# A change to a kernel

A Trainium2 kernel in Tile. Each change is traced through the code before it is run; then its result is given, and at the end why.

## The inputs

From the reference program:

~~~python
D_MODEL = 1024
BATCH = 1
SEQ = 1024
DEPTH = 1
CTX_LEN = 256
GRID_W = 64
N_MIXERS = 3
ALPHA = (2 * DEPTH) ** 0.25
BETA = (8 * DEPTH) ** -0.25
LN_EPS = 1e-6
RMS_EPS = 1e-6
N_MOD = 6
FFN_HIDDEN = -(-8 * D_MODEL // (3 * 256)) * 256
POOL_WINDOWS = (2, 4, 8, 16)
N_POOL_GROUPS = len(POOL_WINDOWS)
POOL_GROUP_DIM = D_MODEL // N_POOL_GROUPS
HGRN_HEAD_DIM = 128
HGRN_HEADS = D_MODEL // HGRN_HEAD_DIM
HGRN_CHUNK = 64
NA_HEAD_DIM = 64
NA_HEADS = D_MODEL // NA_HEAD_DIM
NA_ROWS = 8
NA_COLS = 16
NA_QBLOCK = 16
NA_KBAND = 32
N_POOL_LAYERS = len(range(0, DEPTH, N_MIXERS))
N_HGRN_LAYERS = len(range(1, DEPTH, N_MIXERS))
N_NA_LAYERS = len(range(2, DEPTH, N_MIXERS))
kernel_name = 'hybrid_pool_hgrn2_natten_dit_trunk'
_drawn_inputs = setup_inputs
def setup_inputs(seed: int = 0) -> dict:
    key = jax.random.key(seed)
    ks = jax.random.split(key, 20)
    D = D_MODEL
    F = FFN_HIDDEN
    GD = POOL_GROUP_DIM
    def nrm(k, shape, s):
        return jax.random.normal(k, shape, jnp.float32) * s
    return {
        'x': nrm(ks[0], (BATCH, SEQ, D), 1.0),
        'c': nrm(ks[1], (BATCH, D), 1.0),
        'ctx': nrm(ks[2], (BATCH, CTX_LEN, D), 1.0),
        'c_ctx': nrm(ks[3], (D,), 1.0),
        'mod_w': nrm(ks[4], (DEPTH, D, N_MOD * D), 0.5 * D ** -0.5),
        'mod_b': nrm(ks[5], (DEPTH, N_MOD * D), 0.02),
        'ln_g': 1.0 + nrm(ks[6], (DEPTH, 2, D), 0.02),
        'ln_b': nrm(ks[7], (DEPTH, 2, D), 0.02),
        'ffn_w_in': nrm(ks[8], (DEPTH, D, 2 * F), D ** -0.5),
        'ffn_w_out': nrm(ks[9], (DEPTH, F, D), BETA * F ** -0.5),
        'pool_w': nrm(ks[10], (N_POOL_LAYERS, N_POOL_GROUPS, GD, GD), BETA * GD ** -0.5),
        'pool_scale': 1.0 + nrm(ks[11], (N_POOL_LAYERS, D), 0.02),
        'hgrn_w_in': nrm(ks[12], (N_HGRN_LAYERS, D, 5 * D), D ** -0.5),
        'hgrn_lb_logits': 1.0 + nrm(ks[13], (2, DEPTH, D), 0.02),
        'hgrn_norm_w': 1.0 + nrm(ks[14], (N_HGRN_LAYERS, D), 0.02),
        'hgrn_w_out': nrm(ks[15], (N_HGRN_LAYERS, D, D), BETA * D ** -0.5),
        'na_w_qkv': nrm(ks[16], (N_NA_LAYERS, D, 3 * D), D ** -0.5),
        'na_rpb': nrm(ks[17], (N_NA_LAYERS, NA_HEADS, 2 * NA_ROWS - 1, 2 * NA_COLS - 1), 0.02),
        'na_w_out': nrm(ks[18], (N_NA_LAYERS, D, D), BETA * D ** -0.5),
    }
def setup_inputs(seed=0):
    import zlib
    import numpy as np
    out = dict(_drawn_inputs(seed))
    spreads = {}
    factors = {'mod_b': 4.471, 'pool_scale': 8.0}
    for name, (base, spread) in spreads.items():
        noise = np.random.default_rng([zlib.crc32(name.encode()), seed]).standard_normal(out[name].shape)
        drawn = base * np.exp(spread * noise) if base else spread * noise
        out[name] = __import__('jax').numpy.asarray(drawn.astype(out[name].dtype))
    for name, factor in factors.items():
        out[name] = (out[name] * factor).astype(out[name].dtype)
    return out
~~~

## The kernel

This version passes the check below. Lines that stand in the diff are not repeated here, as marked.

~~~python
from contextlib import ExitStack
import numpy as np
import concourse.bass as bass
import concourse.tile as tile
from concourse import mybir
from concourse._compat import with_exitstack
from concourse.masks import make_identity
F32 = mybir.dt.float32
F32R = mybir.dt.float32r
ACT = mybir.ActivationFunctionType
ALU = mybir.AluOpType
P = 128
D = 1024
T = 1024
F = 2816
KT = D // P
TT = T // P
NF = F // P
HALF = 512
# ... lines 20 to 31 stand in the diff
        m = np.zeros((T, T), np.float64)
        for i in t:
# ... lines 34 to 65 stand in the diff
        nc.tensor.matmul(ps, ll, rh, start=False, stop=last)
# ... lines 67 to 327 stand in the diff
    with tile.TileContext(nc) as tc:
        trunk_kernel(tc, *aps.values(), out)
    r = run_bass_kernel_spmd(nc, [{f"in_{k}": v for k, v in a.items()}], core_ids=[0])
    return r.results[0]["out_0"].reshape(1, T, D)
~~~

## The check

Each version is built for the chip and then run in the instruction-level simulator with its race detector on. The run must end, and the outputs must be finite and agree with the reference within bounds. A version can fail by a data race, a semaphore race, a deadlock, NaN or inf, wrong values, a read of memory that it has not written, or a refusal by the build. The simulator fills memory that was never written with NaN and refuses most reads of bytes that still belong to an earlier tile. Tile gives a tile its slot at its first write; tiles of one tag take their slots in the order in which the code first writes them, while other ready work may be reordered; a deadlock over slots is found when the kernel is built.

## Change 1, to the kernel above

~~~diff
--- before.py
+++ after.py
@@ -20,12 +20,16 @@
 ALPHA = 2.0**0.25
 LN_EPS = 1e-6
 WINDOWS = (2, 4, 8, 16)
-BAND = 144
+REACH = 8
+BAND = P + 2 * REACH
 SH1, SC1, G1, SH2, SC2, G2 = range(6)
-def pool_bands():
+ORDER = ((1, 2, 3, 4), (5, 6, 7, 0))
+N_CONST = 4 * BAND + 4 * 2 * REACH + 2 * 4
+def pool_constants():
     t = np.arange(T)
-    bands = np.zeros((P, 4, 3, BAND), np.float32)
-    sums = np.zeros((4, T), np.float32)
+    mid = np.zeros((P, 4, BAND), np.float32)
+    edge = np.zeros((P, 4, 2, REACH), np.float32)
+    sums = np.zeros((P, 2, 4), np.float32)
     for g, w in enumerate(WINDOWS):
         lo, hi = w // 2, w - 1 - w // 2
         start, end = np.clip(t - lo, 0, T), np.clip(t + hi + 1, 0, T)
@@ -34,32 +38,36 @@
             m[i, start[i] : end[i]] = 1.0 / (end[i] - start[i])
         m -= np.eye(T)
         m = m.astype(np.float32)
-        sums[g] = m.astype(np.float64).sum(1)
-        for kind, s in enumerate((0, 1, TT - 1)):
-            a, b = band_of(s)
-            bands[:, g, kind, : b - a] = m[a:b, s * P : (s + 1) * P].T
-    return bands, sums
-def band_of(s):
-    return max(0, s * P - 8), min(T, s * P + P + 8)
+        mid[:, g] = m[3 * P - REACH : 4 * P + REACH, 3 * P : 4 * P].T
+        edge[:, g, 0] = m[:REACH, :P].T
+        edge[:, g, 1] = m[T - REACH :, T - P :].T
+        s = m.astype(np.float64).sum(1)
+        sums[:, 0, g], sums[:, 1, g] = s[:P], s[T - P :]
+    return np.concatenate([q.reshape(P, -1) for q in (mid, edge, sums)], 1)
 @with_exitstack
 def trunk_kernel(ctx: ExitStack, tc: tile.TileContext, x, c, mod_w, mod_b, ln_g, ln_b, ffn_w_in, ffn_w_out,
-                 pool_w, pool_scale, bands, sums, out):
+                 pool_w, pool_scale, consts, out):
     nc = tc.nc
     keep = ctx.enter_context(tc.tile_pool(name="keep", bufs=1))
     ring = ctx.enter_context(tc.tile_pool(name="ring", bufs=1))
     psum = ctx.enter_context(tc.tile_pool(name="psum", bufs=4, space=bass.MemoryType.PSUM))
-    def kb4(tag, name, bufs, dt=F32, shape=(P, 1024)):
+    dram = ctx.enter_context(tc.tile_pool(name="dram", bufs=1, space=bass.MemoryType.DRAM))
+    def slot(tag, name, bufs, dt=F32, shape=(P, 1024)):
         return ring.tile(list(shape), dt, tag=tag, name=name, bufs=bufs)
     def stage(name, shape=(P, 1024)):
-        return kb4("stg", name, 4, F32, shape)
-    def row(name):
-        return kb4("row", name, 3)
-    def half_kb(name, dt=F32):
-        return ring.tile([P, HALF], dt, tag="tmp", name=name, bufs=4)
-    def bank_a(name):
-        return psum.tile([P, HALF], F32, tag="pa", name=name, bufs=4)
-    def bank_b(name):
-        return psum.tile([P, HALF], F32, tag="pb", name=name, bufs=4)
+        return slot("stg", name, 4, F32, shape)
+    def row(name, shape=(P, 1024)):
+        return slot("row", name, 3, F32, shape)
+    def half_row(name):
+        return slot("tmp", name, 4, F32, (P, HALF))
+    def wh_slot(name, dt=F32R, shape=(P, 4, 256)):
+        return slot("wh", name, 6, dt, shape)
+    def wl_slot(name, dt=F32R, shape=(P, 4, 256)):
+        return slot("wl", name, 6, dt, shape)
+    def bank(name, tag="pm"):
+        return psum.tile([P, HALF], F32, tag=tag, name=name, bufs=4)
+    def small(name, shape, bufs=1, tag=None):
+        return keep.tile(list(shape), F32, tag=tag or name, name=name, bufs=bufs)
     def mm3(ps, lh, ll, rh, rl, first, last):
         nc.tensor.matmul(ps, lh, rh, start=first, stop=False)
         nc.tensor.matmul(ps, lh, rl, start=False, stop=False)
@@ -67,261 +75,406 @@
     def split(hi, lo, src):
         nc.scalar.copy(hi, src)
         nc.vector.tensor_tensor(lo, src, hi.bitcast(F32), ALU.subtract)
-    rows = keep.tile([72, P], F32, tag="rows", name="rows")
+    rows = small("rows", (72, P))
     nc.sync.dma_start(rows[0:8, :], c[0].rearrange("(j p) -> j p", p=P))
     nc.sync.dma_start(rows[8:56, :], mod_b.rearrange("(j p) -> j p", p=P))
     nc.sync.dma_start(rows[56:64, :], ln_g[0].rearrange("(j p) -> j p", p=P))
     nc.sync.dma_start(rows[64:72, :], ln_b[0].rearrange("(j p) -> j p", p=P))
-    xr = keep.tile([P, TT, D], F32, tag="xr", name="xr")
-    xv = x.rearrange("(i p) d -> p i d", p=P)
-    band = [kb4("al", f"band{j}", 3, F32, (P, 2, 3, BAND)) for j in range(2)]
-    for j in range(2):
-        nc.sync.dma_start(band[j], bands[:, 2 * j : 2 * j + 2])
-    for i in range(0, TT, 2):
-        nc.sync.dma_start(xr[:, i : i + 2, :], xv[:, i : i + 2, :])
-    ident = keep.tile([P, P], F32, tag="ident", name="ident")
+    cst = small("consts", (P, N_CONST))
+    nc.sync.dma_start(cst, consts)
+    mid = cst[:, : 4 * BAND].rearrange("p (g t) -> p g t", g=4)
+    edge = cst[:, 4 * BAND : 4 * BAND + 8 * REACH].rearrange("p (g e t) -> p g e t", g=4, e=2)
+    row_sum = cst[:, 4 * BAND + 8 * REACH :].rearrange("p (e g) -> p e g", e=2)
+    xr = [slot(f"xr{i}", f"x{i}", 1) for i in range(TT)]
+    for i in range(TT):
+        nc.sync.dma_start(xr[i], x[i * P : (i + 1) * P, :])
+    def pool_w_raw(tiles):
+        for j, w in enumerate(tiles):
+            nc.sync.dma_start(w, pool_w[2 * j : 2 * j + 2].rearrange("g (k p) d -> p (g k) d", p=P))
+        return tiles
+    wp = pool_w_raw([wh_slot("wp0", F32), wl_slot("wp1", F32)])
+    ident = small("ident", (P, P))
     make_identity(nc, ident)
-    ones = keep.tile([P, P], F32, tag="ones", name="ones")
+    ones = small("ones", (P, P))
     nc.gpsimd.memset(ones, 1.0)
-    eps = keep.tile([P, 1], F32, tag="eps", name="eps")
+    eps = small("eps", (P, 1))
     nc.gpsimd.memset(eps, LN_EPS)
-    cols = keep.tile([P, 72], F32, tag="cols", name="cols")
-    ps = bank_b("ps_cols")
+    cols = small("cols", (P, 72))
+    ps = bank("ps_cols")
     nc.tensor.transpose(ps[:, :72], rows, ident[:72, :72])
     nc.vector.tensor_copy(cols, ps[:, :72])
-    s_col = keep.tile([P, KT], F32, tag="s_col", name="s_col")
+    s_col = small("s_col", (P, KT))
     nc.scalar.activation(s_col, cols[:, 0:8], ACT.Silu)
-    hh = keep.tile([P, KT, T], F32R, tag="hh", name="pt_hi")
-    hl = keep.tile([P, KT, T], F32R, tag="hl", name="pt_lo")
-    def pool_transposed(ct, half):
-        g = ct // 2
-        ps = bank_a(f"ps_pt{ct}_{half}")
-        h0, h1 = half * HALF, (half + 1) * HALF
-        todo = [s for s in range(TT) if band_of(s)[0] < h1 and band_of(s)[1] > h0]
-        for n, s in enumerate(todo):
-            a, b = band_of(s)
-            lo, hi = max(a, h0), min(b, h1)
-            kind = 0 if s == 0 else 2 if s == TT - 1 else 1
-            nc.tensor.matmul(ps[:, lo - h0 : hi - h0], xr[:, s, ct * P : (ct + 1) * P],
-                             band[g // 2][:, g % 2, kind, lo - a : hi - a],
-                             start=n == 0, stop=n == len(todo) - 1, skip_group_check=True)
-        hi_ = hh[:, ct, h0:h1]
-        nc.scalar.copy(hi_, ps)
-        nc.vector.tensor_tensor(hl[:, ct, h0:h1], ps, hi_.bitcast(F32), ALU.subtract)
+    def half_pair(half, name, dt=F32R, shape=(P, KT, HALF)):
+        return [slot(f"h{q}{half}", f"{name}_{q}{half}", 1, dt, shape) for q in "hl"]
+    def pool_spans(half):
+        spans = []
+        pieces = ((P, 0), ) if half == 0 else ((5 * P, 0), (0, 3 * P))
+        for t0, c0 in pieces:
+            t1 = t0 + (HALF if half == 0 else 3 * P if c0 == 0 else P)
+            for s in range(TT):
+                a, b = max(s * P - REACH, REACH), min(s * P + P + REACH, T - REACH)
+                lo, hi = max(a, t0), min(b, t1)
+                if lo < hi:
+                    o = lo - (s * P - REACH)
+                    spans.append((s, c0 + lo - t0, c0 + hi - t0, lambda g, o=o, n=hi - lo: mid[:, g, o : o + n]))
+            if t0 == 0:
+                spans.append((0, c0, c0 + REACH, lambda g: edge[:, g, 0, :]))
+            if t1 == T:
+                spans.append((TT - 1, c0 + t1 - t0 - REACH, c0 + t1 - t0, lambda g: edge[:, g, 1, :]))
+        return spans
+    pt = [half_pair(half, "pt") for half in range(2)]
+    def pool_transposed(half, ct):
+        ps = bank(f"ps_pt{half}_{ct}")
+        spans = pool_spans(half)
+        for n, (s, a, b, rhs) in enumerate(spans):
+            nc.tensor.matmul(ps[:, a:b], xr[s][:, ct * P : (ct + 1) * P], rhs(ct // 2),
+                             start=n == 0, stop=n == len(spans) - 1, skip_group_check=True)
+        hi = pt[half][0][:, ct, :]
+        nc.scalar.copy(hi, ps)
+        nc.vector.tensor_tensor(pt[half][1][:, ct, :], ps, hi.bitcast(F32), ALU.subtract)
     for half in range(2):
         for ct in range(KT):
-            pool_transposed(ct, half)
-    def mod_sum(j):
+            pool_transposed(half, ct)
+    def mod_w_tile(j, k):
+        w = stage(f"mw{j}_{k}")
+        nc.sync.dma_start(w, mod_w[k * P : (k + 1) * P, j * D : (j + 1) * D])
+        return w
+    def accumulate(acc, w, k, first):
+        if first:
+            nc.vector.tensor_scalar(acc, w, s_col[:, k : k + 1], None, ALU.mult)
+        else:
+            nc.vector.scalar_tensor_tensor(acc, w, s_col[:, k : k + 1], acc, ALU.mult, ALU.add)
+    def mod_col(j, on_pe=()):
         acc = row(f"acc{j}")
+        ps = bank(f"ps_col{j}")
+        started = False
         for k in range(KT):
-            w = stage(f"mw{j}_{k}")
-            nc.sync.dma_start(w, mod_w[k * P : (k + 1) * P, j * D : (j + 1) * D])
-            if k == 0:
-                nc.vector.tensor_scalar(acc, w, s_col[:, 0:1], None, ALU.mult)
-            else:
-                nc.vector.scalar_tensor_tensor(acc, w, s_col[:, k : k + 1], acc, ALU.mult, ALU.add)
-        return acc
-    def mod_col(j, plus):
-        acc = mod_sum(j)
-        ps = bank_b(f"ps_col{j}")
+            w = mod_w_tile(j, k)
+            if k not in on_pe:
+                accumulate(acc, w, k, k == 0)
+                continue
+            for n in range(KT):
+                nc.tensor.matmul(ps[:, n : n + 1], w[:, n * P : (n + 1) * P], s_col[:, k : k + 1],
+                                 start=not started, stop=False, skip_group_check=True)
+                started = True
         for n in range(KT):
-            nc.tensor.matmul(ps[:, n : n + 1], acc[:, n * P : (n + 1) * P], ones[:, 0:1], start=True, stop=True)
-        col = keep.tile([P, KT], F32, tag=f"col{j}", name=f"col{j}")
-        nc.vector.scalar_tensor_tensor(col, ps[:, :KT], plus, cols[:, 8 + j * KT : 8 + (j + 1) * KT], ALU.add, ALU.add)
-        return col
+            nc.tensor.matmul(ps[:, n : n + 1], acc[:, n * P : (n + 1) * P], ones[:, 0:1],
+                             start=not started, stop=n == KT - 1, skip_group_check=True)
+            started = True
+        return ps[:, :KT]
     def mod_row(j):
-        acc = mod_sum(j)
-        nc.vector.tensor_tensor(acc[0:1, :], acc[0:1, :], seed_row(j), ALU.add)
+        acc = row(f"acc{j}")
+        seed = stage(f"seed{j}", (1, D))
+        nc.sync.dma_start(seed, mod_b[j * D : (j + 1) * D].rearrange("(o d) -> o d", o=1))
+        for k in range(KT):
+            accumulate(acc, mod_w_tile(j, k), k, k == 0)
+        nc.vector.tensor_tensor(acc[0:1, :], acc[0:1, :], seed, ALU.add)
         banks = []
         for h in range(2):
-            ps = bank_b(f"ps_row{j}_{h}")
+            ps = bank(f"ps_row{j}_{h}")
             nc.tensor.matmul(ps, ones, acc[:, h * HALF : (h + 1) * HALF], start=True, stop=True)
             banks.append(ps)
         return banks
-    def seed_row(j):
-        b = kb4("ol", f"seedrow{j}", 3, F32, (1, 1024))
-        nc.sync.dma_start(b, mod_b[j * D : (j + 1) * D].rearrange("(o d) -> o d", o=1))
-        return b
-    wp = [kb4("ah", f"wp{j}", 3, F32, (P, 4, 256)) for j in range(2)]
-    for j in range(2):
-        nc.sync.dma_start(wp[j], pool_w[2 * j : 2 * j + 2].rearrange("g (k p) d -> p (g k) d", p=P))
+    def bias_col(j):
+        return cols[:, 8 + j * KT : 8 + (j + 1) * KT]
+    sc1 = small("sc1", (P, KT))
+    nc.vector.scalar_tensor_tensor(sc1, mod_col(SC1, (5, 6, 7)), 1.0, bias_col(SC1), ALU.add, ALU.add)
+    wps = [[slot(f"wp{q}{j}", f"wps{q}{j}", 1, F32R, (P, 4, 256)) for j in range(2)] for q in "hl"]
+    for n in range(KT):
+        j, k = n // 4, n % 4
+        hi = wps[0][j][:, k, :]
+        nc.scalar.activation(hi, wp[j][:, k, :], ACT.Copy, scale=sc1[:, n : n + 1])
+        nc.vector.scalar_tensor_tensor(wps[1][j][:, k, :], wp[j][:, k, :], sc1[:, n : n + 1], hi.bitcast(F32),
+                                       ALU.mult, ALU.subtract)
+    def pooled(half, p):
+        banks = []
+        for h in range(2):
+            ps = bank(f"ps_ox{half}_{p}_{h}")
+            for g in (2 * h, 2 * h + 1):
+                dst = ps[:, (g % 2) * 256 : (g % 2 + 1) * 256]
+                for k in range(2):
+                    lh, ll = (q[:, 2 * g + k, p * P : (p + 1) * P] for q in pt[half])
+                    rh, rl = (q[h][:, 2 * (g % 2) + k, :] for q in wps)
+                    mm3(dst, lh, ll, rh, rl, k == 0, k == 1)
+            banks.append(ps)
+        return banks
+    def column_half(h):
+        return slice(h * HALF, (h + 1) * HALF)
+    ox = []
+    for p in range(4):
+        o = (wh_slot, wl_slot)[p % 2](f"ox{p}", F32, (P, 1024))
+        for h, ps in enumerate(pooled(0, p)):
+            nc.scalar.copy(o[:, column_half(h)], ps)
+        ox.append(o)
     psc = row("psc")
     nc.sync.dma_start(psc, pool_scale.partition_broadcast(P))
-    sums_sb = kb4("ol", "sums_sb", 3, F32, (1, 4, 2, P))
-    nc.sync.dma_start(sums_sb, sums)
-    sc1 = mod_col(SC1, 1.0)
-    wph = [kb4("ah", "wph0", 3, F32R, (P, 4, 256)), kb4("al", "wph1", 3, F32R, (P, 4, 256))]
-    wpl = [kb4("oh", "wpl0", 3, F32R, (P, 4, 256)), kb4("oh", "wpl1", 3, F32R, (P, 4, 256))]
-    sh1 = mod_col(SH1, 0.0)
-    vrow = kb4("ol", "vrow", 3, F32, (1, 1024))
-    for g in range(4):
-        ps = bank_b(f"ps_v{g}")
-        for k in range(2):
-            nc.tensor.matmul(ps[:1, :256], sh1[:, 2 * g + k : 2 * g + k + 1], wp[g // 2][:, 2 * (g % 2) + k, :],
-                             start=k == 0, stop=k == 1)
-        nc.vector.tensor_copy(vrow[:, g * 256 : (g + 1) * 256], ps[:1, :256])
-    for j in range(2):
-        for n in range(4):
-            w = wp[j][:, n, :]
-            nc.vector.tensor_scalar(w, w, sc1[:, 4 * j + n : 4 * j + n + 1], None, ALU.mult)
-        split(wph[j], wpl[j], wp[j])
-    pooled = []
-    for i in range(TT):
-        o = kb4(("wl", "wl", "wl", "wh", "wh", "wh", "al", "al")[i], f"ox{i}", 3)
-        for h in range(2):
-            ps = bank_a(f"ps_ox{i}_{h}")
-            for gg in range(2):
-                g = 2 * h + gg
-                dst = ps[:, gg * 256 : (gg + 1) * 256]
-                edge = i in (0, TT - 1)
-                for k in range(2):
-                    lh, ll = (q[:, 2 * g + k, i * P : (i + 1) * P] for q in (hh, hl))
-                    n = 2 * (g % 2) + k
-                    rh, rl = wph[g // 2][:, n, :], wpl[g // 2][:, n, :]
-                    mm3(dst, lh, ll, rh, rl, k == 0, k == 1 and not edge)
-                if edge:
-                    nc.tensor.matmul(dst, sums_sb[:, g, 0 if i == 0 else 1, :], vrow[:, g * 256 : (g + 1) * 256],
-                                     start=False, stop=True)
-            nc.scalar.copy(o[:, h * HALF : (h + 1) * HALF], ps)
-        pooled.append(o)
-    g1 = row("g1")
+    g1 = slot("g1", "g1", 1)
     for h, ps in enumerate(mod_row(G1)):
-        s = slice(h * HALF, (h + 1) * HALF)
-        nc.vector.tensor_tensor(g1[:, s], ps, psc[:, s], ALU.mult)
-    def layer_norm_stats(z, name):
-        st = keep.tile([P, 2, 6], F32, tag="st", name=f"st{name}", bufs=3)
-        for h in range(2):
-            nc.vector.bn_stats(st[:, h, :], z[:, h * HALF : (h + 1) * HALF])
-        mv = keep.tile([P, 4], F32, tag="mv", name=f"mv{name}", bufs=3)
-        nc.vector.bn_aggr(mv[:, 0:2], st)
+        nc.vector.tensor_tensor(g1[:, column_half(h)], ps, psc[:, column_half(h)], ALU.mult)
+    def rstd_of(mv):
         nc.scalar.activation(mv[:, 2:3], mv[:, 1:2], ACT.Sqrt, bias=eps[:, 0:1])
         nc.vector.reciprocal(mv[:, 3:4], mv[:, 2:3])
         return mv[:, 0:1], mv[:, 3:4]
-    for i in range(TT):
-        o = pooled[i]
-        z = xr[:, i, :]
-        nc.gpsimd.tensor_tensor(o, o, g1, ALU.mult)
+    xn_of = {}
+    def first_norm(i):
+        z = xr[i]
+        st = small(f"st{i}", (P, 2, 6), 3, "st")
+        for h in range(2):
+            nc.vector.bn_stats(st[:, h, :], z[:, column_half(h)])
+        mv = small(f"mv{i}", (P, 4), 3, "mv")
+        nc.vector.bn_aggr(mv[:, 0:2], st)
+        mu, rstd = rstd_of(mv)
+        nc.vector.tensor_scalar(z, z, mu, rstd, ALU.subtract, ALU.mult)
+        xn_of[i] = dram.tile([P, D], F32, tag=f"xn{i}", name=f"xn{i}", bufs=1)
+    def keep_rows(half):
+        for i in ORDER[half]:
+            nc.sync.dma_start(xn_of[i], xr[i])
+    gain = small("gain", (P, KT))
+    shift = small("shift", (P, KT))
+    def mod2_piece(q, on_pe):
+        ps = bank(f"ps_m2_{q}")
+        for n, j in enumerate((SC2, SH2)):
+            at = j * D + q * 256
+            tiles = []
+            for kh in range(2):
+                w = stage(f"m2_{j}_{q}_{kh}", (P, 4, 256))
+                nc.sync.dma_start(w, mod_w[kh * HALF : (kh + 1) * HALF, at : at + 256].rearrange(
+                    "(k p) n -> p k n", p=P))
+                tiles.append(w)
+            first = n == 0
+            if on_pe:
+                for k in range(KT):
+                    for m in range(2):
+                        nc.tensor.matmul(ps[:, 2 * n + m : 2 * n + m + 1],
+                                         tiles[k // 4][:, k % 4, m * P : (m + 1) * P], s_col[:, k : k + 1],
+                                         start=first and k == 0 and m == 0, stop=n == 1 and k == KT - 1 and m == 1,
+                                         skip_group_check=True)
+            else:
+                acc = small(f"acc2_{j}_{q}", (P, 256), 2, "acc2")
+                for k in range(KT):
+                    accumulate(acc, tiles[k // 4][:, k % 4, :], k, k == 0)
+                for m in range(2):
+                    nc.tensor.matmul(ps[:, 2 * n + m : 2 * n + m + 1], acc[:, m * P : (m + 1) * P], ones[:, 0:1],
+                                     start=first and m == 0, stop=n == 1 and m == 1, skip_group_check=True)
+        k2 = slice(2 * q, 2 * q + 2)
+        sc, sh = small(f"sc2_{q}", (P, 2), 2, "sc2"), shift[:, k2]
+        nc.vector.scalar_tensor_tensor(sc, ps[:, 0:2], 1.0, bias_col(SC2)[:, k2], ALU.add, ALU.add)
+        nc.vector.tensor_tensor(gain[:, k2], sc, cols[:, 56:64][:, k2], ALU.mult)
+        nc.vector.tensor_tensor(sh, sc, cols[:, 64:72][:, k2], ALU.mult)
+        nc.vector.tensor_tensor(sh, sh, ps[:, 2:4], ALU.add)
+        nc.vector.tensor_tensor(sh, sh, bias_col(SH2)[:, k2], ALU.add)
+    hT = [None, None]
+    def to_hidden_in(half, k):
+        ps = bank(f"ps_h{half}_{k}")
+        for n, i in enumerate(ORDER[half]):
+            nc.tensor.transpose(ps[:, n * P : (n + 1) * P], xr[i][:, k * P : (k + 1) * P], ident)
+        h32 = half_row(f"h32_{half}_{k}")
+        hi, lo = (q[:, k, :] for q in hT[half])
+        nc.scalar.activation(hi, ps, ACT.Identity, bias=shift[:, k : k + 1], scale=gain[:, k : k + 1])
+        nc.vector.tensor_scalar(h32, ps, gain[:, k : k + 1], shift[:, k : k + 1], ALU.mult, ALU.add)
+        nc.vector.tensor_tensor(lo, h32, hi.bitcast(F32), ALU.subtract)
+    def w_in(pair, kh):
+        tiles = []
+        for part in range(2):
+            at = part * F + pair * 256
+            w = stage(f"wi{pair}_{kh}_{part}", (P, 4, 256))
+            nc.sync.dma_start(w, ffn_w_in[kh * HALF : (kh + 1) * HALF, at : at + 256].rearrange(
+                "(k p) n -> p k n", p=P))
+            hi, lo = wh_slot(f"wih{pair}_{kh}_{part}"), wl_slot(f"wil{pair}_{kh}_{part}")
+            split(hi, lo, w)
+            tiles.append((hi, lo))
+        return tiles
+    a_of = {}
+    class Job:
+        def __init__(self, pair, half):
+            self.pair, self.half = pair, half
+            self.banks = {(part, m): bank(f"ps_u{pair}_{half}_{part}_{m}", "pj") for m in range(2) for part in range(2)}
+        def step(self, k, tiles):
+            rh, rl = (q[:, k, :] for q in hT[self.half])
+            for (part, m), ps in self.banks.items():
+                lh, ll = (q[:, k % 4, m * P : (m + 1) * P] for q in tiles[part])
+                mm3(ps, lh, ll, rh, rl, k == 0, k == KT - 1)
+        def finish(self):
+            for m in range(2):
+                f = 2 * self.pair + m
+                a = half_row(f"a{f}_{self.half}")
+                nc.scalar.activation(a, self.banks[0, m], ACT.Silu)
+                nc.vector.tensor_tensor(a, a, self.banks[1, m], ALU.mult)
+                d = dram.tile([P, HALF], F32, tag=f"a{f}_{self.half}", name=f"ad{f}_{self.half}", bufs=1)
+                nc.sync.dma_start(d, a)
+                a_of[f, self.half] = d
+    def whole_job(pair, half, w):
+        job = Job(pair, half)
+        for k in range(KT):
+            job.step(k, w[k // 4])
+        job.finish()
+    for p, i in enumerate(ORDER[0]):
+        o, z = ox[p], xr[i]
+        nc.vector.tensor_tensor(o, o, g1, ALU.mult)
         nc.vector.scalar_tensor_tensor(z, z, ALPHA, o, ALU.mult, ALU.add)
-        mu, rstd = layer_norm_stats(z, f"a{i}")
-        nc.vector.tensor_scalar(z, z, mu, rstd, ALU.subtract, ALU.mult)
-    sc2 = mod_col(SC2, 1.0)
-    sh2 = mod_col(SH2, 0.0)
-    gain = keep.tile([P, KT], F32, tag="gain", name="gain")
-    shift = keep.tile([P, KT], F32, tag="shift", name="shift")
-    nc.vector.tensor_tensor(gain, sc2, cols[:, 56:64], ALU.mult)
-    nc.vector.tensor_tensor(shift, sc2, cols[:, 64:72], ALU.mult)
-    nc.vector.tensor_tensor(shift, shift, sh2, ALU.add)
-    hh = keep.tile([P, KT, T], F32R, tag="hh", name="h_hi")
-    hl = keep.tile([P, KT, T], F32R, tag="hl", name="h_lo")
+        first_norm(i)
+    mod2_piece(0, True)
+    hT[0] = half_pair(0, "h")
+    w0 = [w_in(0, 0)]
+    job = Job(0, 0)
+    for q in range(4):
+        if q + 1 < 4:
+            mod2_piece(q + 1, False)
+        if q == 1:
+            w0.append(w_in(0, 1))
+        for k in (2 * q, 2 * q + 1):
+            to_hidden_in(0, k)
+        for k in (2 * q, 2 * q + 1):
+            job.step(k, w0[k // 4])
+    job.finish()
+    w1 = [w_in(1, kh) for kh in range(2)]
+    whole_job(1, 0, w1)
+    def second_half_rows(p, bent):
+        i = ORDER[1][p]
+        z = xr[i]
+        for h, ps in enumerate(pooled(1, p)):
+            o, s = half_row(f"o{i}_{h}"), column_half(h)
+            if bent is None:
+                nc.vector.tensor_tensor(o, ps, g1[:, s], ALU.mult)
+            else:
+                for g in range(2):
+                    s2 = slice(g * 256, (g + 1) * 256)
+                    nc.vector.scalar_tensor_tensor(o[:, s2], bent[:, h * HALF + g * 256 : h * HALF + (g + 1) * 256],
+                                                   row_sum[:, 1 if i else 0, 2 * h + g : 2 * h + g + 1], ps[:, s2],
+                                                   ALU.mult, ALU.add)
+                nc.vector.tensor_tensor(o, o, g1[:, s], ALU.mult)
+            nc.vector.scalar_tensor_tensor(z[:, s], z[:, s], ALPHA, o, ALU.mult, ALU.add)
+        first_norm(i)
+    for p in range(2):
+        second_half_rows(p, None)
+    sh1 = small("sh1", (P, KT))
+    nc.vector.tensor_tensor(sh1, mod_col(SH1), bias_col(SH1), ALU.add)
+    wp = pool_w_raw([stage(f"wpr{j}", (P, 4, 256)) for j in range(2)])
+    acc = row("acc_v")
+    for n in range(KT):
+        dst = acc[:, (n // 2) * 256 : (n // 2 + 1) * 256]
+        if n % 2 == 0:
+            nc.vector.tensor_scalar(dst, wp[n // 4][:, n % 4, :], sh1[:, n : n + 1], None, ALU.mult)
+        else:
+            nc.vector.scalar_tensor_tensor(dst, wp[n // 4][:, n % 4, :], sh1[:, n : n + 1], dst, ALU.mult, ALU.add)
+    bent = row("bent")
+    for h in range(2):
+        ps = bank(f"ps_v{h}")
+        nc.tensor.matmul(ps, ones, acc[:, column_half(h)], start=True, stop=True)
+        nc.scalar.copy(bent[:, column_half(h)], ps)
+    for p in range(2, 4):
+        second_half_rows(p, bent)
+    hT[1] = half_pair(1, "h")
+    for k in range(KT):
+        to_hidden_in(1, k)
+    whole_job(1, 1, w1)
     for half in range(2):
-        for k in range(KT):
-            ps = bank_b(f"ps_h{half}_{k}")
-            for n in range(4):
-                nc.tensor.transpose(ps[:, n * P : (n + 1) * P], xr[:, 4 * half + n, k * P : (k + 1) * P], ident)
-            h32 = half_kb(f"h32_{half}_{k}")
-            s = slice(half * HALF, (half + 1) * HALF)
-            nc.scalar.activation(h32, ps, ACT.Identity, bias=shift[:, k : k + 1], scale=gain[:, k : k + 1])
-            split(hh[:, k, s], hl[:, k, s], h32)
-    def ln_row(name, src):
-        r = row(name)
+        keep_rows(half)
+    whole_job(0, 1, [w_in(0, kh) for kh in range(2)])
+    for pair in range(2, NF // 2):
+        if pair == 8:
+            g2 = slot("g1", "g2", 1)
+            for h, ps in enumerate(mod_row(G2)):
+                nc.vector.tensor_copy(g2[:, column_half(h)], ps)
+        w = [w_in(pair, kh) for kh in range(2)]
+        for half in range(2):
+            whole_job(pair, half, w)
+    PLACES = [("xr0", "xr1"), ("xr2", "xr3"), ("xr4", "xr5"), ("xr6", "xr7"), ("wph0", "wpl0"), ("wph1", "wpl1"),
+              "h0", "h0", "h0", "h0", "h1", "h1", "h1", "h1",
+              ("xr0", "xr1"), ("xr2", "xr3"), ("xr4", "xr5"), ("xr6", "xr7"), ("wph0", "wpl0"), ("wph1", "wpl1"),
+              "h0", "h0"]
+    RELOADED = ["h1", "h1", "h1", "h1", ("xr0", "xr1"), ("xr2", "xr3"), ("xr4", "xr5"), ("xr6", "xr7"),
+                ("wph0", "wpl0"), ("wph1", "wpl1")]
+    block = {}
+    def w_out(f, place, again=""):
+        w = stage(f"wo{f}{again}")
+        nc.sync.dma_start(w, ffn_w_out[f * P : (f + 1) * P, :])
+        if isinstance(place, str):
+            at, tiles = block.get(place, (4, None))
+            if at == 4:
+                at, tiles = 0, half_pair(int(place[1]), f"wo{f}{again}", F32R, (P, 4, 1024))
+            block[place] = (at + 1, tiles)
+            hi, lo = (q[:, at, :] for q in tiles)
+        else:
+            hi, lo = (slot(tag, f"wo{f}{again}_{tag}", 1, F32R) for tag in place)
+        split(hi, lo, w)
+        return hi, lo
+    def hidden(f, half):
+        src = half_row(f"ar{f}_{half}")
+        nc.sync.dma_start(src, a_of[f, half])
+        a = wl_slot(f"as{f}_{half}", F32R, (P, 2, HALF))
+        split(a[:, 0, :], a[:, 1, :], src)
+        return a
+    def out_steps(banks, f_list, a, w, first, last):
+        for b, ps in enumerate(banks):
+            t, s = slice((b // 2) * P, (b // 2 + 1) * P), column_half(b % 2)
+            for f in f_list:
+                hi, lo = w[f]
+                mm3(ps, a[f][:, 0, t], a[f][:, 1, t], hi[:, s], lo[:, s], first and f == f_list[0],
+                    last and f == f_list[-1])
+            if last:
+                yield b, ps
+    def bring_row(name, src):
+        r = wh_slot(name, F32, (P, 1024))
         nc.sync.dma_start(r, src.partition_broadcast(P))
         return r
-    def w_in_half(f, part):
-        w = stage(f"wi{f}_{part}", (P, KT, P))
-        at = part * F + f * P
-        nc.sync.dma_start(w, ffn_w_in[:, at : at + P].rearrange("(k p) n -> p k n", p=P))
-        wh = kb4("wh", f"wih{f}_{part}", 3, F32R, (P, KT, P))
-        wl = kb4("wl", f"wil{f}_{part}", 3, F32R, (P, KT, P))
-        split(wh, wl, w)
-        return wh, wl
-    w_next = [w_in_half(0, 0), w_in_half(0, 1)]
-    acc = mod_row(G2)
-    g2 = row("g2")
-    for h, ps in enumerate(acc):
-        nc.vector.tensor_copy(g2[:, h * HALF : (h + 1) * HALF], ps)
-    lg, lb = ln_row("ln1g", ln_g[0]), ln_row("ln1b", ln_b[0])
-    def residual(i):
-        z = xr[:, i, :]
-        nc.vector.scalar_tensor_tensor(z, z, ALPHA, lg, ALU.mult, ALU.mult)
-        nc.vector.scalar_tensor_tensor(z, lb, ALPHA, z, ALU.mult, ALU.add)
-    def hidden(f, ws):
-        gate, up = [], []
-        for banks, (wh, wl) in ((gate, ws[0]), (up, ws[1])):
-            for half in range(2):
-                ps = bank_a(f"ps_u{f}_{len(gate)}_{len(up)}")
-                s = slice(half * HALF, (half + 1) * HALF)
-                for k in range(KT):
-                    mm3(ps, wh[:, k, :], wl[:, k, :], hh[:, k, s], hl[:, k, s], k == 0, k == KT - 1)
-                banks.append(ps)
-        ah = kb4("ah", f"ah{f}", 3, F32R)
-        al = kb4("al", f"al{f}", 3, F32R)
-        for half in range(2):
-            s = slice(half * HALF, (half + 1) * HALF)
-            sg = half_kb(f"sg{f}_{half}")
-            nc.scalar.activation(sg, gate[half], ACT.Silu)
-            nc.vector.tensor_tensor(sg, sg, up[half], ALU.mult)
-            split(ah[:, s], al[:, s], sg)
-        return ah, al
-    def w_out_rows(f):
-        w = stage(f"wo{f}")
-        nc.sync.dma_start(w, ffn_w_out[f * P : (f + 1) * P, :])
-        nc.vector.tensor_tensor(w, w, g2, ALU.mult)
-        oh = kb4("oh", f"oh{f}", 3, F32R)
-        ol = kb4("ol", f"ol{f}", 3, F32R)
-        split(oh, ol, w)
-        return oh, ol
-    def out_tile(i, group, emit):
-        for h in range(2):
-            ps = bank_b(f"ps_y{i}_{h}_{len(group)}")
-            s = slice(h * HALF, (h + 1) * HALF)
-            t = slice(i * P, (i + 1) * P)
-            for n, ((ah, al), (oh, ol)) in enumerate(group):
-                mm3(ps, ah[:, t], al[:, t], oh[:, s], ol[:, s], n == 0, n == len(group) - 1)
-            emit(i, s, ps)
-    def add_into(i, s, ps):
-        nc.vector.tensor_tensor(xr[:, i, s], xr[:, i, s], ps, ALU.add)
-    groups = [(2 * j, 2 * j + 1) for j in range(NF // 2)]
-    a_of, w_of = {}, {}
-    norm2 = None
-    done = 0
-    for f in range(NF):
-        ws = w_next
-        if f + 1 < NF:
-            w_next = [w_in_half(f + 1, 0), w_in_half(f + 1, 1)]
-        a_of[f] = hidden(f, ws)
-        w_of[f] = w_out_rows(f)
-        if f == 0:
-            for i in range(TT):
-                residual(i)
-        ready = f == NF - 1
-        while done < len(groups) and (groups[done][1] < f or ready):
-            if done == len(groups) - 1:
-                break
-            group = [(a_of.pop(n), w_of.pop(n)) for n in groups[done]]
-            for i in range(TT):
-                out_tile(i, group, add_into)
-            done += 1
-    group = [(a_of.pop(n), w_of.pop(n)) for n in groups[-1]]
-    lg, lb = ln_row("ln2g", ln_g[1]), ln_row("ln2b", ln_b[1])
-    for i in range(TT):
-        out_tile(i, group, add_into)
-        z = xr[:, i, :]
-        mu, rstd = layer_norm_stats(z, f"b{i}")
-        nc.vector.tensor_scalar(z, z, mu, rstd, ALU.subtract, ALU.mult)
-        nc.vector.tensor_tensor(z, z, lg, ALU.mult)
-        nc.vector.tensor_tensor(z, z, lb, ALU.add)
-        nc.sync.dma_start(out[i * P : (i + 1) * P, :], z)
+    w_of = {}
+    lg1 = lb1 = lg2 = lb2 = None
+    def residual(half):
+        res = []
+        for p, i in enumerate(ORDER[half]):
+            z = row(f"res{i}") if p else wh_slot(f"res{i}", F32, (P, 1024))
+            nc.sync.dma_start(z, xn_of[i])
+            nc.vector.scalar_tensor_tensor(z, z, ALPHA, lg1, ALU.mult, ALU.mult)
+            nc.vector.scalar_tensor_tensor(z, lb1, ALPHA, z, ALU.mult, ALU.add)
+            res.append(z)
+        return res
+    for half in range(2):
+        order = list(range(NF)) if half == 0 else list(range(10, NF)) + list(range(10))
+        head, tail = 2, 5 if half else 4
+        cuts = [order[:head]] + [[f] for f in order[head : NF - tail]] + [order[NF - tail :]]
+        banks = [bank(f"ps_y{half}_{b}", "pj" if b < 4 else "pm") for b in range(8)]
+        a = {}
+        res = None
+        for n, f_list in enumerate(cuts):
+            for f in f_list:
+                if half == 0:
+                    w_of[f] = w_out(f, PLACES[f])
+                elif f < 10:
+                    w_of[f] = w_out(f, RELOADED[f], "r")
+                a[f] = hidden(f, half)
+            if half == 0 and n == 6:
+                lg1, lb1 = bring_row("lg1", ln_g[0]), bring_row("lb1", ln_b[0])
+                lg2, lb2 = bring_row("lg2", ln_g[1]), bring_row("lb2", ln_b[1])
+            if n == len(cuts) - 4:
+                res = residual(half)
+            for b, ps in out_steps(banks, f_list, a, w_of, n == 0, n == len(cuts) - 1):
+                p, h = b // 2, b % 2
+                i, z, s = ORDER[half][p], res[p], column_half(h)
+                y = half_row(f"y{i}_{h}")
+                nc.vector.tensor_tensor(y, ps, g2[:, s], ALU.mult)
+                nc.vector.tensor_tensor(z[:, s], z[:, s], y, ALU.add)
+                if h == 0:
+                    st = small(f"su{i}", (P, 2, 6), 3, "st")
+                nc.vector.bn_stats(st[:, h, :], z[:, s])
+                if h == 1:
+                    mv = small(f"mw{i}", (P, 4), 3, "mv")
+                    nc.vector.bn_aggr(mv[:, 0:2], st)
+                    mu, rstd = rstd_of(mv)
+                    for s in (column_half(0), column_half(1)):
+                        nc.vector.scalar_tensor_tensor(z[:, s], z[:, s], mu, lg2[:, s], ALU.subtract, ALU.mult)
+                        nc.vector.scalar_tensor_tensor(z[:, s], z[:, s], rstd, lb2[:, s], ALU.mult, ALU.add)
+                        nc.sync.dma_start(out[i * P : (i + 1) * P, s], z[:, s])
 def kernel(**inputs):
     import concourse.bacc as bacc
     from concourse.bass_utils import run_bass_kernel_spmd
     nc = bacc.Bacc("TRN2", target_bir_lowering=False, num_devices=1)
-    bands, sums = pool_bands()
     a = {k: np.ascontiguousarray(inputs[k]) for k in
          ("x", "c", "mod_w", "mod_b", "ln_g", "ln_b", "ffn_w_in", "ffn_w_out", "pool_w", "pool_scale")}
     for k in ("x", "mod_w", "mod_b", "ln_g", "ln_b", "ffn_w_in", "ffn_w_out", "pool_w", "pool_scale"):
         a[k] = a[k][0]
-    a["bands"] = bands
-    a["sums"] = np.ascontiguousarray(np.stack([sums[:, :P], sums[:, T - P :]], 1)[None])
+    a["consts"] = pool_constants()
     aps = {k: nc.dram_tensor(f"in_{k}", v.shape, mybir.dt.from_np(v.dtype), kind="ExternalInput").ap()
            for k, v in a.items()}
     out = nc.dram_tensor("out_0", (T, D), F32, kind="ExternalOutput").ap()
~~~

### Trace

**Step 1, the hunks.**
- Constants: `pool_bands` becomes `pool_constants`, packed as `mid`, `edge` and `sums` in `[P, 648]`.
- Helpers: `slot`, `wh`/`wl` with 6 slots, `tmp` 4, `row` 3, `stg` 4; PSUM tags `pm` and `pj`, 4 banks each; a DRAM pool.
- Load: `cst`, eight tags `xr0..7`, raw `wp`.
- Pooling: `pool_spans`, `pt` under `hh0/hl0/hh1/hl1`.
- Modulation: `mod_col` partly on TensorE, `mod_row`, `mod2_piece`.
- FFN: `Job`, `w_in`; activations and normalised rows go through DRAM.
- Output: `PLACES`, `RELOADED`, `out_steps` over eight banks, then the final norm.
- Host: `a["consts"]`.

**Step 2, does SBUF hold it?** Ring, per partition:
- `stg` 16384, `row` 12288, `tmp` 8192
- `wh` 24576, `wl` 24576
- `xr*` 32768, four `h` tags at 16384 = 65536
- four `wp*` 16384, `g1` 4096

The sum is 204800 bytes.

Keep, in 32-byte units:
- rows 512, consts 2592, ident 512, ones 512, eps 32, cols 288
- s_col, sc1, gain, shift and sh1 at 32 each = 160
- st 3×64 = 192, mv 3×32 = 96
- acc2 2048, sc2 64

That is 7008, so 211808 in all. The Trainium skill's SBUF page gives 224 − 16, about 208 KiB, which is 212992. The margin is about 1,200 bytes. The old layout, formed the same way, comes to roughly 211264. It fits, narrowly. PSUM is 4 + 4 banks of 2 KiB, exactly eight.

**Step 3, constants.** `mid[:, g] = m[376:520, 384:512].T` is 128×144, matching `BAND`. Tokens 8 to 1015 have unclipped windows for w = 16 (t−8 ≥ 0, t+8 ≤ 1024), so one Toeplitz block serves them all. Columns are 576 + 64 + 8 = 648 = `N_CONST`. The views `(g t)`, `(g e t)`, `(e g)` match the reshape order.

**Step 4, is each pooled column covered, with the right accumulation?**
- Half 0: tokens 128..640. s=0 gives 128..136 with o = 136; s=1 gives 128..264 with o = 8; s=5 gives 632..640 with o = 0.
- Half 1, first piece: 640..1024, where s=7 clips to 1016 and the edge span fills columns 376..384.
- Half 1, second piece: `t1 = 128`, s=0 covers 8..128 with o = 16, s=1 covers 120..128, and the edge fills 384..392.

Column order 5, 6, 7, 0 equals `ORDER[1]`. The lambdas bind `o` and `n` as defaults. `start=n == 0` clears the written-bits of the whole bank once. Each later column is overwritten at first touch and added to where spans overlap, as the PSUM page states.

**Step 5, `mod_col` on TensorE.** For SC1, k = 0..4 go into `acc` (k=0 by `tensor_scalar`, so `acc` is initialised) and k = 5..7 go to PSUM. Only (k=5, n=0) has `start`. Columns 1..7 then find clear bits and overwrite; k = 6, 7 and the `ones` matmuls add. With `on_pe=()` the first `ones` matmul starts. `mod2_piece` has four columns and one `start`, before columns 1, 2, 3 are touched. No second `start` cuts an open sum. In `pooled`, the second group starts only after the first group's three-part products for k=1 are finished, and `start` clears bits, not data.

**Step 6, operand legality.** Each DVE instruction has at most one PSUM tensor: in `finish`, `a` is already in SBUF, and `o` combines `bent` from SBUF with `ps`. GpSimd touches only `ones`, `eps` and the identity. The F32R operands are written as F32R by ACT or DVE. `ACT.Copy` with `scale=sc1[:, n : n + 1]` is a per-partition pointer scale, which the ScalarE page allows. The ACT and DVE forms of `h32` may differ by a rounding, but `lo` is taken against the actual `hi`.

**Step 7, weights and edges.** Channel tile n = 2g+k maps to `wp[n//4][:, n%4]`, and `pooled` reads `q[h][:, 2*(g%2)+k]`: the same place. The shift term needs row sums only in tiles 0 and 7, since interior sums are zero. `p in range(2, 4)` gives i = 7 and 0, and `1 if i else 0` selects the matching sums. Tiles 5 and 6 take `None`.

**Step 8, slot cycles in the first phase.**
- `wh` order: wp0, ox0, ox2, then wih0 ×4 (the seventh takes wp0's slot, free after `wps`), then pair 1's four. The last two wait for job (0,0), which does not depend on them.
- `w1` holds four slots through the second-half rows, where nothing allocates `wh`; `pool_w_raw` there uses `stg`.
- `mod_row` holds one `stg` slot for the seed and rotates three.
- `hT[0]` follows the last read of `pt[0]` in `pooled(0, 3)`; `hT[1]` follows `pooled(1, 3)`.

No tile waits on a later one of its own tag.

**Step 9, the output phase.** `xr*` slots are reused only after `keep_rows` has read them into `xn_of`; Tile's release covers all accessors, and `residual` reads back through the DRAM tile.

In `PLACES`, f 0–3 and 14–17 share `xr`; 4–5 and 18–19 share `wp`; 6–9 and 20–21 use `h0`; 10–13 use `h1`. At f=20, `at == 4` makes a new `h0` tile, whose predecessor ends with f=9's matmuls.

In half 1 the order is 10..21, 0..9. f=0 reloads into `h1` after f=13, f=4 into `xr0/xr1` after f=14, and f=8 into `wp` after f=18. Each predecessor is used earlier in the list.

**Step 10, banks and small slots there.** All eight banks are held by `ps_y`, and `hidden` and `w_out` need none. The tail holds 4 or 5 `a` tiles in six `wl` slots; four followed by half 1's head of two makes six. `wh` holds lg1, lb1, lg2, lb2 and one `res`, with one left for half 1's. `row` holds the other three `res` tiles, filled at n=14 of 18 cuts, before the tail frees banks. `out_steps` is iterated even when it yields nothing, so its matmuls are issued. `start` is true only in cut 0 and `stop` only in the last.

**Step 11, algebra and first reads.** `gain` and `shift` fold in ln_g and ln_b; the residual is ALPHA·(xn·lg1 + lb1), and `g2` multiplies the product afterwards. `st` is created at h=0 and filled at h=1 before `bn_aggr`. `a_of` covers all 22 f for both halves, since jobs (0,0), (1,0), (1,1), (0,1) and pairs 2..10 run before the first `hidden`.

**Step 12, weighing.** No fault was met. The riskiest new access is the reuse of `xr`, `h` and `wp` slots for output weights; `nc.sync.dma_start(xn_of[i], xr[i])`, issued before those slots' first rewrites, together with the half 1 order, closes it. What remains is the narrow SBUF margin and builder checks that are not printed. The forecast is that the version passes.

Verdict before the run: it passes the check (chance of passing: 83 in 100).

### Result

The version passed the check.

## Why change 1 passed

A near version deadlocked:

~~~text
DeadlockException: Deadlock detected!
Tile res3_4381 (needed by I-4382, InstDMACopy from kernel.py::424) is waiting for a slot of tag 'row' of pool 'ring' (bufs=3); all of that tag's slots are held by acc5_4060, res1_4373, res2_4377.
Tile wo0r_h1_5055 (needed by I-5057, InstTensorCopy from kernel.py::76) is waiting for a slot of tag 'hh1' of pool 'ring' (bufs=1); all of that tag's slots are held by wo10_h1_4195.
Tile ps_row5_0_4088 (needed by I-4089, InstMatmult from kernel.py::176) is waiting for a slot of tag 'ps' of pool 'psum' (bufs=8); all of that tag's slots are held by ps_y0_0_3798, ps_y0_1_3799, ps_y0_2_3800, ps_y0_3_3801, ps_y0_4_3802, ps_y0_5_3803, ps_y0_6_3804, ps_y0_7_3805.
[cut]
~~~

From that version to this one (the hunks that bear on the fault; 4 others are left out):

~~~diff
--- before.py
+++ after.py
@@ -374,4 +374,8 @@
     whole_job(0, 1, [w_in(0, kh) for kh in range(2)])
     for pair in range(2, NF // 2):
+        if pair == 8:
+            g2 = slot("g1", "g2", 1)
+            for h, ps in enumerate(mod_row(G2)):
+                nc.vector.tensor_copy(g2[:, column_half(h)], ps)
         w = [w_in(pair, kh) for kh in range(2)]
         for half in range(2):
@@ -417,9 +421,9 @@
         return r
     w_of = {}
-    g2 = lg1 = lb1 = lg2 = lb2 = None
+    lg1 = lb1 = lg2 = lb2 = None
     def residual(half):
         res = []
-        for i in ORDER[half]:
-            z = row(f"res{i}")
+        for p, i in enumerate(ORDER[half]):
+            z = row(f"res{i}") if p else wh_slot(f"res{i}", F32, (P, 1024))
             nc.sync.dma_start(z, xn_of[i])
             nc.vector.scalar_tensor_tensor(z, z, ALPHA, lg1, ALU.mult, ALU.mult)
@@ -442,8 +446,4 @@
                 a[f] = hidden(f, half)
             if half == 0 and n == 6:
-                acc = mod_row(G2)
-                g2 = wh_slot("g2", F32, (P, 1024))
-                for h, ps in enumerate(acc):
-                    nc.vector.tensor_copy(g2[:, column_half(h)], ps)
                 lg1, lb1 = bring_row("lg1", ln_g[0]), bring_row("lb1", ln_b[0])
                 lg2, lb2 = bring_row("lg2", ln_g[1]), bring_row("lb2", ln_b[1])
~~~

The easiest place to break is the output phase. There `banks = [bank(f"ps_y{half}_{b}", "pj" if b < 4 else "pm") for b in range(8)]` takes all eight PSUM slots until each bank's last product is read.

The near version called `mod_row(G2)` inside that phase, at `n == 6`. By its message, `ps_row5_0` waits for a slot while `ps_y0_0` to `ps_y0_7` hold all eight. Those banks are freed by `nc.vector.tensor_tensor(y, ps, g2[:, s], ALU.mult)`, and that `g2` comes from `ps_row5`. The cycle follows from these lines. `acc5` cannot be released either, so with `res1` and `res2` it fills `row`, and `res3` waits. The `wo0r_h1` wait is likely a consequence.

Here `if pair == 8:` runs `mod_row(G2)` before any `ps_y` is written. The FFN jobs use `pj`, so its two `pm` banks are available, and `g2` lands in tag `g1`, whose last reader is earlier. `wh_slot(f"res{i}", F32, (P, 1024))` for the first residual leaves three for the three `row` slots. Whether four residuals in three slots would alone deadlock is not run.

The rule, from the code and the message: when all of a tag's slots are held, a tile needed to free every one of them must not wait for a slot of that tag.

On a chip. No chip run of this version is shown, and a pass in the simulator leaves that open.

The trace in hindsight. The forecast was right. Step 10 came nearest: it saw all eight banks held by `ps_y`, nothing in `hidden` or `w_out` needing one, and one `res` in `wh` with three in `row`. It did not say that `g2` is finished before those banks are taken, and step 8 looked at `mod_row` only for `stg`; that gap is where the near version deadlocked. Step 12 named the reuse of weight slots as riskiest, which the near version's cycle does not support. Recounted: 204800 + 7008 = 211808 bytes, margin about 1,200; 18 cuts in half 0, residual at n = 14. The pass settles the doubt about the narrow SBUF margin and the unprinted builder checks.

To carry over. When a phase holds every PSUM slot until its epilogue, check that each operand of the epilogue that itself needs a PSUM slot, such as a gate row built by matmul, is produced before the phase takes the slots. Count the scratch tiles that such a late producer would keep held as well.
